# Four-layer linear-attention network with gated-delta, HGRN and GLA mixers and FFNs

A Trainium2 kernel in Tile, and a series of changes to it. Each change is traced through the code, then its result is given.

The kernel takes 512 tokens of width 1024 through four layers, each a mixer (`gdn`, `hgrn`, `gla`, `gdn`) followed by `ffn`, and every sub-layer ends in `down_norm`, which adds the residual and applies a layer norm. The large weight products use `mm3` on operands split into `hi` and `lo` parts, with x^T kept in `self.xT` and weights streamed through the `raw` and `wsplit` pools. `down_norm` accumulates the second half of the output in `mx` banks and interleaves `down`, `norm` and `tr` per block of 128 tokens, with the PE order fixed by `manual_schedule`. Phases are generators: `next(self.nxt)` starts the next phase's projections in `begin` while the current phase finishes. The residual x goes to DRAM in `self.x_dram` during a mixer and comes back through `get_x`; dependencies between engines, and the slots of each tag, are tracked from the tile accesses.

## The inputs

The reference program's inputs, by name, type and shape:

~~~text
x: float32 [1, 512, 1024]
gdn_w_in: float32 [2, 1024, 4112]
gdn_conv_w: float32 [2, 4, 3072]
gdn_a_log: float32 [2, 8]
gdn_dt_bias: float32 [2, 8]
gdn_norm_w: float32 [2, 128]
gdn_w_out: float32 [2, 1024, 1024]
hgrn_w_in: float32 [1, 1024, 4096]
hgrn_lb_logits: float32 [4, 1024]
hgrn_norm_w: float32 [1, 128]
hgrn_w_out: float32 [1, 1024, 1024]
gla_w_in: float32 [1, 1024, 3088]
gla_w_gk2: float32 [1, 16, 512]
gla_b_gk: float32 [1, 512]
gla_norm_w: float32 [1, 256]
gla_w_out: float32 [1, 1024, 1024]
mix_ln_g: float32 [4, 1024]
mix_ln_b: float32 [4, 1024]
ffn_w_in: float32 [4, 1024, 5632]
ffn_w_down: float32 [4, 2816, 1024]
ffn_ln_g: float32 [4, 1024]
ffn_ln_b: float32 [4, 1024]
~~~

## The kernel

This version passes the check below. Parts that the changes do not touch are left out, as marked.

~~~python
from contextlib import ExitStack
from itertools import chain, repeat
import concourse.bass as bass
import concourse.tile as tile
from concourse import mybir
from concourse._compat import with_exitstack
F32 = mybir.dt.float32
F32R = mybir.dt.float32r
I32 = mybir.dt.int32
U8 = mybir.dt.uint8
AF = mybir.ActivationFunctionType
ALU = mybir.AluOpType
AX = mybir.AxisListType
PSUM = bass.MemoryType.PSUM
P = 128
T = 512
D = 1024
NT = T // P
KD = D // P
DEPTH = 4
DFF = 2816
NF = DFF // P
ALPHA = (2 * DEPTH) ** 0.25
LN_EPS = 1e-5
RMS_EPS = 1e-6
L2_EPS = 1e-6
H = 8
DK = 128
SCALE = DK ** -0.5
GLA_H = 4
GLA_TAU = 16.0
RSQRT_MAGIC = float(0x5F3759DF)
class Net:
    def __init__(self, ctx, tc, a, out):
        self.tc, self.nc, self.a, self.out = tc, tc.nc, a, out
        pool = lambda name, bufs, **kw: ctx.enter_context(tc.tile_pool(name=name, bufs=bufs, **kw))
        self.cp = pool("const", 1)
        self.raw = pool("raw", 2)
        self.wsp = pool("wsplit", 4)
        self.xp = pool("xT", 1)
        self.ar = pool("arena", 1)
        self.col = pool("cols", 2)
        self.mid = pool("mid", 1)
        self.dr = pool("dram", 2, space=bass.MemoryType.DRAM)
        self.acc = pool("acc", 4, space=PSUM)
        self.mx = pool("mx", 4, space=PSUM)
        self.n = 0
        self.deferred, self.late, self.lmask = [], [], None
        self.lo_eng = self.nc.vector
        self.xT = tuple(self.xp.tile([P, KD, T], F32R, name=n) for n in ("xTh", "xTl"))
        self.consts()
    def nm(self, s):
        self.n += 1
        return f"{s}_{self.n}"
    NRES = 8
    BUFS = {"st": 22, "sv": 5, "tr": 3, "on": 4, "vz": 6, "yy": 2}
    def t2(self, tag, shape=(P, 512), dt=F32, s="t"):
        return self.ar.tile(list(shape), dt, tag=tag, name=self.nm(s), bufs=self.BUFS[tag])
    def pair(self, dt=F32, s="yy"):
        return self.t2("yy", (P, 2, 512), dt, s)
    def big(self, dt=F32):
        return self.ar.tile([P, 4, 512], dt, tag="nt", name=self.nm("nt"), bufs=2)
    def small(self, shape, dt=F32, tag=None, s="c", bufs=None):
        kw = {"bufs": bufs} if bufs else {}
        return self.col.tile(list(shape), dt, tag=tag or s, name=self.nm(s), **kw)
    def bank(self, pool, shape, s="ps"):
        return pool.tile(list(shape), F32, tag="b", name=self.nm(s))
    def consts(self):
        nc, cp = self.nc, self.cp
        V, G = nc.vector, nc.gpsimd
        c = lambda shape, dt, name: cp.tile(shape, dt, tag=name, name=name)
        self.ident = c([P, P], F32, "ident")
        G.memset(self.ident, 0.0)
        G.affine_select(out=self.ident, in_=self.ident, pattern=[[-1, P]], compare_op=ALU.not_equal,
                        fill=1.0, base=0, channel_multiplier=1)
        self.sel = c([40, H], F32R, "sel")
        V.tensor_tensor(self.sel, self.ident[:40, 0:H], self.ident[:40, 32:32 + H], ALU.add)
        self.ones = c([P, P], F32, "ones")
        G.memset(self.ones, 1.0)
        self.incl = c([P, P], F32, "incl")
        G.affine_select(out=self.incl, in_=self.ones, pattern=[[1, P]], compare_op=ALU.is_ge,
                        fill=0.0, base=0, channel_multiplier=-1)
        pi = self.t2("sv", (P, 1), I32, s="pi")
        G.iota(pi, pattern=[[0, 1]], base=0, channel_multiplier=1)
        pm = c([P, 1], I32, "pm")
        V.tensor_scalar(pm, pi, 31, None, ALU.bitwise_and)
        self.hi16 = c([P, 2], F32, "hi16")
        V.tensor_copy(self.hi16[:, 0:1], pm)
        V.tensor_scalar(self.hi16[:, 1:2], self.hi16[:, 0:1], 16.0, None, ALU.is_ge)
        V.tensor_scalar(self.hi16[:, 0:1], self.hi16[:, 1:2], -1.0, 1.0, ALU.mult, ALU.add)
        self.eye16 = c([P, 16, 16], F32, "eye16")
        G.memset(self.eye16, 0.0)
        G.affine_select(out=self.eye16, in_=self.eye16, pattern=[[1, 16], [-1, 16]],
                        compare_op=ALU.not_equal, fill=1.0, base=0, channel_multiplier=0)
    PAIRS = ((1, 0), (2, 1), (3, 2), (2, 0), (3, 0), (3, 1))
    def level_masks(self):
        G = self.nc.gpsimd
        self.lmask = {}
        for b in (1, 4):
            m = P // (4 * b)
            t = self.t2("sv", (P, 6, m, b), s="mt")
            G.memset(t, 1.0)
            for g, (_, i) in enumerate(self.PAIRS):
                for sign, base in ((1, -b * i), (-1, b * i + b - 1)):
                    G.affine_select(out=t[:, g], in_=t[:, g], pattern=[[-4 * b * sign, m]] + [[0, b]] * (b > 1),
                                    compare_op=ALU.is_ge, fill=0.0, base=base, channel_multiplier=sign)
            self.lmask[b] = self.cp.tile([P, 6, m, b], U8, tag=f"lm{b}", name=f"lm{b}")
            G.tensor_copy(self.lmask[b], t)
    def rsqrt(self, dst, x, n, key):
        V = self.nc.vector
        w = self.small([P, 3, n], F32, tag=f"rsq{key}", s="rsq")
        a, b, y = w[:, 0], w[:, 1], w[:, 2]
        V.tensor_scalar(y.bitcast(I32), x.bitcast(I32), -0.5, RSQRT_MAGIC, ALU.mult, ALU.add)
        for it in range(3):
            V.tensor_tensor(a, y, y, ALU.mult)
            V.scalar_tensor_tensor(b, a, -0.5, x, ALU.mult, ALU.mult)
            V.scalar_tensor_tensor(dst if it == 2 else y, b, 1.5, y, ALU.add, ALU.mult)
    def split_w(self, raw, shape, eng=None):
        nc = self.nc
        hi = self.wsp.tile(shape, F32R, tag="hi", name=self.nm("whi"))
        nc.scalar.copy(hi, raw)
        lo = self.wsp.tile(shape, F32R, tag="lo", name=self.nm("wlo"))
        (eng or nc.vector).tensor_tensor(lo, raw, hi.bitcast(F32), ALU.subtract)
        return hi, lo
    def load(self, view, shape):
        raw = self.raw.tile(shape, F32, tag="raw", name=self.nm("wraw"))
        self.nc.sync.dma_start(raw, view)
        return raw
    def funits(self, w, c0, n=2, eng=None):
        raw = self.load(w[:, c0:c0 + n * P].rearrange("(k p) c -> p k c", p=P), [P, KD, n * P])
        for j in range(n):
            yield self.split_w(raw[:, :, j * P:(j + 1) * P], [P, KD, P], eng)
    def narrow(self, view):
        nc = self.nc
        raw = self.mid.tile([P, KD, 16], F32, tag="rawb", name=self.nm("rawb"))
        nc.sync.dma_start(raw, view.rearrange("(k p) c -> p k c", p=P))
        wt = self.t2("sv", (P, KD, 48), F32R, s="wn")
        nc.gpsimd.memset(wt.bitcast(F32), 0.0)
        nc.vector.tensor_copy(wt[:, :, 0:16], raw)
        nc.vector.tensor_tensor(wt[:, :, 32:48], raw, wt[:, :, 0:16].bitcast(F32), ALU.subtract)
        return wt, None
    def proj2(self, w, c0):
        for wt in self.funits(w, c0):
            yield self.proj(wt)
    def mm3(self, out, a, b, start, stop):
        mm = self.nc.tensor.matmul
        (ah, al), (bh, bl) = a, b
        mm(out, ah, bl, start=start, stop=False)
        mm(out, ah, bh, start=False, stop=False)
        mm(out, al, bh, start=False, stop=stop)
    def proj(self, wt, m=P):
        ps = self.bank(self.acc, [P, T], "pj")
        self.proj_cols(ps, wt, slice(0, T), m)
        return ps
    def proj_cols(self, ps, wt, s, m=P):
        (wh, wl), (xh, xl) = wt, self.xT
        if wl is None:
            for k in range(KD):
                for x in (xl, xh):
                    self.nc.tensor.matmul(ps[:m, s], wh[:, k], x[:, k, s], start=k == 0 and x is xl,
                                          stop=k == KD - 1 and x is xh)
            return
        for k in range(KD):
            self.mm3(ps[:m, s], (wh[:, k], wl[:, k]), (xh[:, k, s], xl[:, k, s]), k == 0, k == KD - 1)
    def begin(self, wts):
        yield
        pss = [self.bank(self.acc, [P, T], "pj") for _ in wts]
        for i, (ps, (wt, m)) in enumerate(zip(pss, wts)):
            self.proj_cols(ps, wt, slice(0, 256), m)
            if i < 3:
                yield
        for ps, (wt, m) in zip(pss, wts):
            self.proj_cols(ps, wt, slice(256, 512), m)
        return pss
    def put_xT(self, i, src, e, gb=None):
        nc = self.nc
        xh, xl = self.xT
        ps = self.bank(self.mx, [P, 4, P], "xtp")
        for k in range(4):
            nc.tensor.transpose(ps[:, k], src[:, k * P:(k + 1) * P], self.ident)
        dst = (slice(None), slice(4 * e, 4 * e + 4), slice(i * P, (i + 1) * P))
        if gb is not None:
            t = self.t2("tr", (P, 4, P), s="xt")
            for k in range(4):
                f = 4 * e + k
                fg, fb = gb[:, f:f + 1], gb[:, KD + f:KD + f + 1]
                if k % 2:
                    nc.vector.tensor_scalar(t[:, k], ps[:, k], fg, fb, ALU.mult, ALU.add)
                else:
                    nc.scalar.activation(t[:, k], ps[:, k], AF.Identity, scale=fg, bias=fb)
            ps = t
        nc.scalar.copy(xh[dst], ps)
        done = nc.vector.tensor_tensor(xl[dst], ps, xh[dst].bitcast(F32), ALU.subtract)
        self.xT_done = done.ins
    def get_x(self):
        x = []
        for i in range(NT):
            x.append([self.t2("st", s="x") for _ in range(2)])
            for e in range(2):
                self.nc.sync.dma_start(x[i][e], self.x_dram[i * P:(i + 1) * P, e * 512:(e + 1) * 512])
        return x
    def early(self, unit):
        while self.late:
            self.late.pop(0)()
        return unit()
    def load_x(self):
        self.x_dram = self.a["x"][0]
        x = []
        def load(i):
            x.append([self.t2("st", s="x") for _ in range(2)])
            for e in range(2):
                self.nc.sync.dma_start(x[i][e], self.x_dram[i * P:(i + 1) * P, e * 512:(e + 1) * 512])
        def tr(i):
            for e in range(2):
                self.put_xT(i, x[i][e], e)
        load(0), load(1)
        with self.tc.manual_schedule(engines={mybir.EngineType.PE, mybir.EngineType.Activation}):
            tr(0), tr(1)
            self.late = [lambda: load(2), lambda: load(3)]
            next(self.nxt)
            self.early(int)
            next(self.nxt)
            tr(2)
            next(self.nxt)
            tr(3)
            next(self.nxt)
    def split_w1(self, raw, dst):
        nc = self.nc
        hi, lo = dst
        nc.scalar.copy(hi, raw)
        nc.vector.tensor_tensor(lo, raw, hi.bitcast(F32), ALU.subtract)
        return hi, lo
    def kblocks(self, w, dh, k0, k1, tags=()):
        while k0 < k1:
# ... lines 235 to 237 left out
            for j in range(0, n, 2):
                m = min(2, n - j)
                if tags:
# ... lines 241 to 247 left out
                    for q in range(m):
                        yield k0 + j + q, self.split_w1(raw[:, j + q], dst[2 * q:2 * q + 2])
                    tags = tags[1:]
                    continue
                hi, lo = self.split_w(raw[:, j:j + m], [P, m, 512])
                for q in range(m):
                    yield k0 + j + q, (hi[:, q], lo[:, q])
            k0 += n
    def mm_tok(self, ps, i, kt, wt, start, stop):
        s = slice(i * P, (i + 1) * P)
        self.mm3(ps, (kt[0][:, s], kt[1][:, s]), wt, start, stop)
    def vblock(self, w, c0, dst):
        ps = [self.bank(self.acc, [P, 512], "vp") for _ in range(NT)]
        xh, xl = self.xT
        for k, wt in self.kblocks(w[:, c0:c0 + 512], 0, 0, KD):
            for i in range(NT):
                self.mm_tok(ps[i], i, (xh[:, k], xl[:, k]), wt, k == 0, k == KD - 1)
            if k == KD - 1:
                for i in range(NT):
                    self.nc.scalar.copy(dst[:, i], ps[i])
            if k % 2:
                yield
    def down_part(self, kt, w, k0, dh, pool, alpha):
        ps = [self.bank(pool, [P, 512], "dn") for _ in range(NT)]
        k1 = k0 + len(kt)
        for k, wt in self.kblocks(w, dh, k0, k1):
            for i in range(NT):
                self.mm_tok(ps[i], i, kt[k - k0], wt, k == k0, k == k1 - 1)
        for i in range(NT):
            self.add_x(ps[i], i, dh, alpha)
    def add_x(self, ps, i, dh, alpha):
        s = self.x[i][dh]
        self.nc.vector.scalar_tensor_tensor(s, s, alpha, ps, ALU.mult, ALU.add)
        return s
    def down_norm(self, kt, w, k0, pools, alpha, g, b, to_dram, to_out, rtags):
# ... lines 283 to 285 left out
        for v in (g, b):
            for e in range(2):
                t = self.t2("vz", s="lnw")
                nc.gpsimd.dma_start(t, v[e * 512:(e + 1) * 512].partition_broadcast(P))
                lnw.append(t)
        if not to_out:
            gb = self.columns(self.rows([v.rearrange("(k p) -> k p", p=P) for v in (g, b)]), "lngb")
        stats = self.small([P, NT, 2, 6], s="bnst")
        self.down_part(kt, w, k0, 0, pools[0], alpha)
        for i in range(NT):
# ... lines 296 to 298 left out
        for k, wt in self.kblocks(w, 1, k0, k0 + kr):
            for i in range(NT):
                self.mm_tok(ps[i], i, kt[k - k0], wt, k == k0, False)
        res = list(self.kblocks(w, 1, k0 + kr, k0 + n, rtags))
        next(self.nxt)
        if to_dram:
            self.x_dram = self.dr.tile([T, D], F32, tag="xd", name=self.nm("xd"))
        def norm(i):
            V.bn_stats(stats[:, i, 1], self.add_x(ps[i], i, 1, alpha))
            c = self.small([P, 6], s="lnc", bufs=4)
            mean, var, vh, rstd, z, shift = (c[:, k:k + 1] for k in range(6))
            V.bn_aggr(c[:, 0:2], stats[:, i])
            V.tensor_scalar(vh, var, LN_EPS, -0.5, ALU.add, ALU.mult)
            V.tensor_scalar(rstd.bitcast(I32), vh.bitcast(I32), -0.5, RSQRT_MAGIC - float(0x40400000), ALU.mult, ALU.add)
            for _ in range(3):
                V.scalar_tensor_tensor(z, rstd, vh, rstd, ALU.mult, ALU.mult)
                V.scalar_tensor_tensor(rstd, z, 1.5, rstd, ALU.add, ALU.mult)
            x = self.x[i]
            if to_out:
                for e in range(2):
                    V.scalar_tensor_tensor(x[e], x[e], mean, lnw[e], ALU.subtract, ALU.mult)
                    V.scalar_tensor_tensor(x[e], x[e], rstd, lnw[2 + e], ALU.mult, ALU.add)
                    store(i, e, self.out[0])
                return
            V.scalar_tensor_tensor(shift, mean, -1.0, rstd, ALU.mult, ALU.mult)
            for e in range(2):
                if i == NT - 1 and e == 0:
                    V.tensor_scalar(x[e], x[e], mean, rstd, ALU.subtract, ALU.mult)
                else:
                    nc.scalar.activation(x[e], x[e], AF.Identity, bias=shift, scale=rstd)
        def store(i, e, dst):
            nc.sync.dma_start(dst[i * P:(i + 1) * P, e * 512:(e + 1) * 512], self.x[i][e])
        def affine(i):
            for e in range(2):
                r = self.x[i][e]
                first = nc.gpsimd.tensor_tensor(r, r, lnw[e], ALU.mult)
                if i == 0:
                    self.tc.add_manual_dep(first.ins, self.xT_done.name, mybir.DependencyInfo(
                        mybir.DependencyClass.Sync, mybir.DependencyReason.DATA), reason="x^T first")
                nc.gpsimd.tensor_tensor(r, r, lnw[2 + e], ALU.add)
                if to_dram:
                    store(i, e, self.x_dram)
        def down(i, k1, k2):
            for k, wt in res[k1:k2]:
                self.mm_tok(ps[i], i, kt[k - k0], wt, k == k0, k == k0 + n - 1)
        def tr(i):
            for e in range(2):
                self.put_xT(i, self.x[i][e], e, gb)
        with self.tc.manual_schedule(engines={mybir.EngineType.PE}):
            for i in range(NT):
                cut = 0 if to_out or i < 2 else i - 1
                down(i, 0, cut)
                if cut:
                    tr(i - 2)
                down(i, cut, None)
                norm(i)
            if not to_out:
                next(self.nxt)
                tr(2)
                next(self.nxt)
                tr(3)
                next(self.nxt)
        if not to_out:
            with self.tc.manual_schedule(engines={mybir.EngineType.Pool}):
                for i in range(NT):
                    affine(i)
    def ffn(self, layer, last):
        nc, a = self.nc, self.a
        w_in, w_dn = a["ffn_w_in"][layer], a["ffn_w_down"][layer]
        kt = []
        gu, uu = (self.funits(w_in, c0, eng=self.lo_eng) for c0 in (0, DFF))
        pss = yield from self.begin([(next(u), P) for u in (gu, gu, uu, uu)])
        def up(f0, f1, pss=None):
            for f in range(f0, f1, 2):
                big = self.big(F32R) if f - f0 < 4 else None
                if pss is None or f > f0:
                    pss = [*self.proj2(w_in, f * P), *self.proj2(w_in, DFF + f * P)]
                for j in range(2):
                    s = self.t2("tr", s="sg")
                    nc.scalar.activation(s, pss[j], AF.Silu)
                    nc.vector.tensor_tensor(s, s, pss[2 + j], ALU.mult)
                    kt.append(self.split_t(s, "vz" if f + j == 11 else "st", big and (big[:, 2 * j], big[:, 2 * j + 1])))
        up(0, 12, pss)
        for dh in range(2):
            self.down_part(kt[:12], w_dn, 0, dh, self.mx, ALPHA)
        up(12, NF)
        self.down_norm(kt[12:], w_dn, 12, (self.mx, self.mx), 1.0, a["ffn_ln_g"][layer], a["ffn_ln_b"][layer],
                       not last, last, ("yy", "sv"))
    def out_proj(self, ys, w, layer):
        def parts():
            for h, y in enumerate(chain(ys, self.flush())):
                hi, lo = self.xT[0][:, h], self.xT[1][:, h]
                self.nc.scalar.copy(hi, y)
                self.nc.vector.tensor_tensor(lo, y, hi.bitcast(F32), ALU.subtract)
                yield hi, lo
        self.x = self.get_x()
        self.down_norm(Lazy(parts(), KD), w, 0, (self.acc, self.mx), ALPHA, self.a["mix_ln_g"][layer],
                       self.a["mix_ln_b"][layer], False, False, ("nt", "sv"))
    def split_t(self, s, tag, dst):
        hi, lo = dst or (self.t2(tag, dt=F32R, s="hhi"), self.t2(tag, dt=F32R, s="hlo"))
        self.nc.scalar.copy(hi, s)
        self.nc.vector.tensor_tensor(lo, s, hi.bitcast(F32), ALU.subtract)
        return hi, lo
    def rows(self, views):
        n = sum(v.shape[0] for v in views)
        st = self.mid.tile([n, P], F32, tag="stage", name=self.nm("stage"))
        r = 0
        for v in views:
            self.nc.gpsimd.dma_start(st[r:r + v.shape[0], :], v)
            r += v.shape[0]
        return st
    def columns(self, st, tag):
        n = st.shape[0]
        ps = self.bank(self.mx, [P, n], "stp")
        self.nc.tensor.transpose(ps, st, self.ident[:n, :n])
        t = self.mid.tile([P, n], F32, tag=tag, name=self.nm(tag))
        self.nc.vector.tensor_copy(t, ps)
        return t
    def tok(self, src, dst=None):
        ps = self.bank(self.mx, [P, NT, P], "tp")
        for i in range(NT):
            self.nc.tensor.transpose(ps[:, i], src[:, i * P:(i + 1) * P], self.ident)
        if dst is not None:
            self.nc.scalar.copy(dst, ps)
        return ps
    def head_stats(self, on, ss, i):
        junk = self.small([P, P], s="junk", bufs=1)
        self.nc.scalar.activation(junk, on, AF.Square, accum_out=ss[:, i:i + 1])
    def finish(self, heads, ss, dv, nw, tag, facs=None):
        nc, V, G = self.nc, self.nc.vector, self.nc.gpsimd
        n = len(heads)
        c = self.small([P, 2, n * NT], s="occ", bufs=2)
        if facs is not None:
            V.scalar_tensor_tensor(c[:, 0], ss, SCALE * SCALE / dv, facs[1], ALU.mult, ALU.mult)
            V.tensor_scalar(c[:, 0], c[:, 0], RMS_EPS, None, ALU.add)
        else:
            V.tensor_scalar(c[:, 0], ss, SCALE * SCALE / dv, RMS_EPS, ALU.mult, ALU.add)
        self.rsqrt(c[:, 1], c[:, 0], n * NT, "o")
        if facs is not None:
            V.scalar_tensor_tensor(c[:, 1], c[:, 1], SCALE, facs[0], ALU.mult, ALU.mult)
        else:
            V.tensor_scalar(c[:, 1], c[:, 1], SCALE, None, ALU.mult)
        todo = [(on, k, e) for k, (ons, gates) in enumerate(heads) for e, on in enumerate(ons)]
        for (on, k, e), eng in zip(todo, (V, G) * 2):
            eng.tensor_tensor(on, on, c[:, 1, k * NT:(k + 1) * NT, None].broadcast_to([P, NT, P]), ALU.mult)
        self.deferred += [(on, nw[e], heads[k][1][e], tag) for on, k, e in todo]
    def flush(self):
        todo, self.deferred = self.deferred, []
        for n, (on, nw, gate, tag) in enumerate(todo):
            pt = self.bank(self.mx, [P, T], "ytp")
# ... lines 449 to 456 left out
            self.nc.vector.scalar_tensor_tensor(y, pt, nw, gate, ALU.mult, ALU.mult)
            yield y
    def gdn(self, layer, j):
        nc, a = self.nc, self.a
        V, S, G, mm = nc.vector, nc.scalar, nc.gpsimd, nc.tensor.matmul
        w = a["gdn_w_in"][j]
        wn = self.narrow(w[:, 4096:4112])
        cw = self.rows([a["gdn_conv_w"][j].rearrange("t (f p) -> (t f) p", p=P), a["gdn_norm_w"][j:j + 1, :]])
        par = self.mid.tile([P, 2, H], F32, tag="par", name=self.nm("par"))
        nc.gpsimd.dma_start(par[:, 0], a["gdn_a_log"][j].partition_broadcast(P))
        nc.gpsimd.dma_start(par[:, 1], a["gdn_dt_bias"][j].partition_broadcast(P))
        qu, ku = (self.funits(w, c0, eng=self.lo_eng) for c0 in (0, 1024))
        pb, *pre = yield from self.begin([(wn, 48), (next(qu), P), (next(qu), P), self.early(lambda: (next(ku), P))])
        pre = [pre[:2], (p for p in [pre[2], None])]
        with self.tc.high_priority():
            ba = self.t2("tr", s="ba")
            ba_copy = S.copy(ba[:48], pb[:48])
            pb = self.bank(self.mx, [P, NT, 48], "bat")
            for i in range(NT):
                nc.tensor.transpose(pb[:, i], ba[:48, i * P:(i + 1) * P], self.ident[:48, :48])
            pt = self.small([P, NT, 16], s="bat", bufs=1)
            V.tensor_copy(pt, pb[:, :, 32:48])
            V.tensor_tensor(pt, pt, pb[:, :, 0:16], ALU.add)
            cw = self.columns(cw, "cw")
            HC = H * NT
            names = ["beta", "y", "n", "e", "s", "s2", "p", "G", "Gl", "dl", "gam", "b2", "irk", "fac"]
            cols = self.mid.tile([P, len(names), HC], F32, tag="gcols", name=self.nm("gcols"))
            C = {nme: cols[:, k] for k, nme in enumerate(names)}
            C |= {"eG": C["s"], "neG": C["s2"], "fac2": C["p"]}
            hv = lambda t: t.rearrange("p (h c) -> p h c", c=NT)
            S.activation(hv(C["beta"]), pt[:, :, 0:8].rearrange("p c h -> p h c"), AF.Exp, scale=-1.0)
            V.tensor_scalar(C["beta"], C["beta"], 1.0, None, ALU.add)
            V.reciprocal(C["beta"], C["beta"])
            bc = lambda t: t[:, :, None].broadcast_to([P, H, NT])
            y, n, e, s, s2, p = (C[k] for k in ("y", "n", "e", "s", "s2", "p"))
            V.tensor_tensor(hv(y), pt[:, :, 8:16].rearrange("p c h -> p h c"), bc(par[:, 1]), ALU.add)
            V.scalar_tensor_tensor(n, y, -1.0, y, ALU.mult, ALU.min)
            S.activation(e, n, AF.Exp)
            with self.tc.issue_after(ba_copy.ins):
                S.activation(par[:, 0], par[:, 0], AF.Exp)
            V.tensor_scalar(s2, e, 2.0, None, ALU.add)
# ... lines 498 to 519 left out
            gr = self.mid.tile([40, T], F32R, tag="grh", name=self.nm("gr"))
# ... lines 521 to 523 left out
        def conv(ps, tile_no, dst, keep=True):
            if not keep:
                src = self.t2("vz", s="raw")
                S.copy(src, ps)
                ps = src
            wc = lambda t: cw[:, t * 24 + tile_no:t * 24 + tile_no + 1]
            S.activation(dst, ps, AF.Copy, scale=wc(3))
            silus()
            for t in (2, 1, 0):
                n = T - 3 + t
                V.scalar_tensor_tensor(dst[:, T - n:], ps[:, :n], wc(t), dst[:, T - n:], ALU.mult, ALU.add)
            pending.append(dst)
        def silus():
            while pending:
                t = pending.pop()
                S.activation(t, t, AF.Silu)
        pending = []
        ys = []
        NB = 4
# ... lines 543 to 559 left out
        for b in range(H // NB):
# ... lines 561 to 639 left out
            def steps(h):
                k, q, am, kd = st[h]
                vk, zg = vz[h]
                U = nt4[:, h - b * NB]
# ... lines 644 to 646 left out
                for i in range(NT):
# ... lines 648 to 675 left out
                    st_s = s_new
                    yield
                fin[h % NB] = ([on], [([zg], 0)])
            if b + 1 < H // NB:
                ahead = decays(b + 1)
            fin, oss = [None] * NB, self.small([P, NB, NT], s="oss", bufs=3)
            gens = [steps(h) for h in hs]
            while gens:
                gens = [x for x in gens if next(x, 0) is None]
            hsl = slice(b * NB * NT, (b + 1) * NB * NT)
            self.finish(fin, oss.rearrange("p h i -> p (h i)"), DK, [cw[:, 96:97]], "yy",
                        (C["fac"][:, hsl], C["fac2"][:, hsl]))
        self.out_proj(ys, a["gdn_w_out"][j], layer)
    def solve(self, nt):
        nc = self.nc
        V, S, G, mm = nc.vector, nc.scalar, nc.gpsimd, nc.tensor.matmul
        hc = nt.shape[1]
        sv = lambda shape, s: self.t2("sv", shape, s=s)
        quads = [slice(32 * q, 32 * q + 32) for q in range(4)]
        half = [slice(32 * q, 32 * q + 16) for q in range(4)]
        u = self.small([P, 384], tag="sx", s="u16", bufs=2)[:, :272]
        U = u[:, :256].rearrange("p (i k) -> p i k", k=16)
        G.tensor_copy(U, self.eye16)
        xt = sv((P, 16, 2, 16), "xt")
        for r in quads:
            V.transpose(xt[r].rearrange("p c e s -> p c (e s)"),
                        nt[r, :, r].rearrange("p h (e c) -> p c e h", e=2))
        m = self.small([P, 384], tag="sx", s="m16", bufs=2)[:, :272]
        M = m[:, :256].rearrange("p (i k) -> p i k", k=16)
        V.tensor_scalar(M, xt[:, :, 0], self.hi16[:, 0:1], None, ALU.mult)
        V.scalar_tensor_tensor(M, xt[:, :, 1], self.hi16[:, 1:2], M, ALU.mult, ALU.add)
        dg = lambda t: t.rearrange("p (a x) -> p a x", a=2)[:, :, :128].rearrange("p a (i k) -> p a i k", k=16)
        u8, m8 = dg(u), dg(m)
        for c in range(1, 8):
            pr = self.small([P, 2, 7, 7], tag="prd", s="prd", bufs=2)
            V.tensor_tensor(pr[:, :, :c, :c], u8[:, :, :c, :c], m8[:, :, c:c + 1, :c].broadcast_to([P, 2, c, c]), ALU.mult)
            V.tensor_reduce(u8[:, :, :c, c], pr[:, :, :c, :c], AX.X, ALU.add)
        pr = sv((P, 8, 8, 8), "pr8")
        z = self.small([P, 8, 8], s="z8", bufs=1)
        V.tensor_tensor(pr, U[:, 0:8, None, 0:8].broadcast_to([P, 8, 8, 8]),
                        M[:, None, 8:16, 0:8].broadcast_to([P, 8, 8, 8]), ALU.mult)
        V.tensor_reduce(z, pr, AX.X, ALU.add)
        V.tensor_tensor(pr, z[:, :, None, :].broadcast_to([P, 8, 8, 8]),
                        U[:, 8:16, 8:16].rearrange("p c j -> p j c")[:, None].broadcast_to([P, 8, 8, 8]), ALU.mult)
        V.tensor_reduce(U[:, 0:8, 8:16], pr, AX.X, ALU.add)
        td, ud = sv((P, hc, 32), "td"), sv((P, hc, 32), "ud")
        for dst, src in ((td, U), (ud, U.rearrange("p s c -> p c s"))):
            V.transpose(dst.rearrange("p h (e c) -> p c e h", e=2), src[:, :, None, :].broadcast_to([P, 16, 2, 16]))
        yield 3
        py = self.bank(self.mx, [P, 2, hc, 16], "iy")
        S.activation(py.rearrange("p a h c -> p (a h c)"), self.ident[:, None, :].broadcast_to([P, 4, P]), AF.Copy, scale=0.0)
# ... lines 727 to 731 left out
        S.copy(yt, py[:, 0])
        yield 1
        for i in range(hc):
            for r in half:
# ... lines 736 to 738 left out
        V.transpose(td, ud)
        yield 1
        y2 = sv((P, hc, 32), "y2")
        pu = self.bank(self.mx, [P, hc, 32], "iu")
# ... lines 743 to 844 left out
    def decay_chains(self, heads):
# ... lines 846 to 852 left out
        ob = [self.bank(self.mx, [P, NT, P], "ob") for _ in heads]
        ons, st = [self.t2("on", (P, NT, P), s="on") for _ in heads], [None] * n
        for i in range(NT):
            for e, (q, am, pt, kt, v) in enumerate(heads):
                mm(ob[e][:, i], am[:, i], v[:, i], start=True, stop=i == 0)
                if i > 0:
                    sn = self.small([P, P], s="Sst", bufs=7)
                    if i == 1:
                        V.tensor_copy(sn, su[e][:, 0])
                    else:
                        V.scalar_tensor_tensor(sn, st[e], pt[:, i - 1:i], su[e][:, i - 1], ALU.mult, ALU.add)
                    st[e] = sn
                    mm(ob[e][:, i], q[:, i * P:(i + 1) * P], sn, start=False, stop=True)
                self.nc.scalar.copy(ons[e][:, i], ob[e][:, i])
                self.head_stats(ons[e][:, i], ss[:, e], i)
        return ons, ss
    def hgrn(self, layer, j):
        nc, a = self.nc, self.a
        V, S = nc.vector, nc.scalar
# ... lines 872 to 875 left out
        c = self.mid.tile([P, 4, H], F32, tag="par", name=self.nm("lbc"))
# ... lines 877 to 886 left out
        V.tensor_tensor(lg, lg, mxv[:, None, :].broadcast_to([P, DEPTH, H]), ALU.mult)
        V.tensor_copy(lb, lg[:, 0])
        for l in range(1, layer + 1):
            V.tensor_tensor(lb, lb, lg[:, l], ALU.add)
        V.tensor_tensor(lb, lb, lg[:, 0], ALU.subtract)
        V.tensor_scalar(oml, lb, -1.0, 1.0, ALU.mult, ALU.add)
        if self.lmask is None:
            self.level_masks()
        fu, qu = (self.funits(w, c0, eng=self.lo_eng) for c0 in (1024, 0))
        pre = yield from self.begin([(next(u), P) for u in (fu, fu, qu, qu)])
        ys = []
        for h0 in range(0, H, 2):
            hd = [[], []]
            for e, pf in enumerate(pre[:2] if h0 == 0 else self.proj2(w, 1024 + h0 * P)):
                h = h0 + e
                f, k = self.t2("sv", s="f"), self.t2("st", s="k")
                S.activation(f, pf, AF.Sigmoid)
                S.activation(k, pf, AF.Sigmoid, scale=-1.0)
                V.tensor_scalar(f, f, oml[:, h:h + 1], lb[:, h:h + 1], ALU.mult, ALU.add)
                V.tensor_scalar(k, k, oml[:, h:h + 1], None, ALU.mult)
                hd[e] += [f, k]
            for e, pq in enumerate(pre[2:] if h0 == 0 else self.proj2(w, h0 * P)):
                q = self.t2("st", s="q")
                S.activation(q, pq, AF.Sigmoid)
                V.tensor_tensor(q, q, pq, ALU.mult)
                hd[e].append(q)
            def heads():
                gens = [self.decay_head(hd[e][2], hd[e][1], hd[e][0], res[e]) for e in range(2)]
                while gens:
                    gens = [g for g in gens if next(g, 0) is None]
                    yield
            def gates():
                for g0 in (h0 - 2, h0):
                    for pr in self.proj2(w, 3072 + g0 * P):
                        zg = self.t2("vz", s="zg")
                        S.activation(zg, pr, AF.Sigmoid)
                        V.tensor_tensor(zg, zg, pr, ALU.mult)
                        zgs.append(zg)
                        yield
                    if g0 < h0:
                        ys.extend(self.flush())
# ... lines 928 to 934 left out
            self.finish([([on], [(zgs, (h0 + e) % 4)]) for e, on in enumerate(ons)], ss.rearrange("p h i -> p (h i)"), P,
                        [cw[:, 32:33]], "st")
        self.out_proj(ys, a["hgrn_w_out"][j], layer)
    def gla(self, layer, j):
        nc, a = self.nc, self.a
        V, S, G, mm = nc.vector, nc.scalar, nc.gpsimd, nc.tensor.matmul
        w = a["gla_w_in"][j]
        cw = self.columns(self.rows([a["gla_b_gk"][j].rearrange("(h p) -> h p", p=P),
                                     a["gla_norm_w"][j].rearrange("(e p) -> e p", p=P)]), "cw")
        wn = self.narrow(w[:, 3072:3088])
        w2f = self.t2("sv", (80, 512), s="w2f")
        G.memset(w2f, 0.0)
        for r in (0, 32, 64):
            nc.sync.dma_start(w2f[r:r + 16], a["gla_w_gk2"][j])
        if self.lmask is None:
            self.level_masks()
        ku, qu = (self.funits(w, c0, eng=self.lo_eng) for c0 in (512, 0))
        pb, *pre = yield from self.begin([(wn, 48), (next(ku), P), (next(ku), P), (next(qu), P)])
        pre = {512: pre[:2], 0: (p or self.proj(next(qu)) for p in (pre[2], None))}
        gf = self.t2("tr", s="gf")
        first = S.copy(gf[:16], pb[32:48])
        with self.tc.issue_after(first.ins):
            w2 = self.mid.tile([80, 512], F32R, tag="grh", name=self.nm("w2"))
            S.copy(w2, w2f)
            V.tensor_tensor(w2[32:48], w2f[32:48], w2[32:48].bitcast(F32), ALU.subtract)
        V.tensor_tensor(gf[:16], gf[:16], pb[:16], ALU.add)
        gk = self.t2("tr", dt=F32R, s="gk")
        G.memset(gk.bitcast(F32), 0.0)
        for r in (0, 32):
# ... lines 964 to 966 left out
        for h0 in range(0, GLA_H, 2):
            hd = [[], []]
            for e in range(2):
                h = h0 + e
                pz = self.bank(self.mx, [P, T], "pz")
                mm(pz, w2[:, h * P:(h + 1) * P], gk[:80], start=True, stop=True)
                z, f = self.t2("tr", s="z"), self.t2("sv", s="f")
                S.activation(z, pz, AF.Identity, bias=cw[:, h:h + 1])
                V.scalar_tensor_tensor(f, z, -1.0, z, ALU.mult, ALU.min)
# ... lines 976 to 978 left out
                S.activation(f, f, AF.Exp, scale=1.0 / GLA_TAU)
                hd[e].append(f)
            for c0 in (512, 0):
                for e, ps in enumerate(pre[c0] if h0 == 0 else self.proj2(w, c0 + h0 * P)):
                    t = self.t2("st", s="qk")
                    S.copy(t, ps)
                    hd[e].append(t)
            for e in range(2):
                h = h0 + e
                f, k, q = hd[e]
                res = []
                def gates():
                    for g0 in (h0, h0 + 1):
                        for pr in self.proj2(w, 2048 + 2 * g0 * P):
                            zg = self.t2("vz", s="zg")
                            S.activation(zg, pr, AF.Silu)
                            zgs.append(zg)
                            yield
                        if g0 == h0:
                            ys.extend(self.flush())
# ... lines 999 to 1007 left out
class Lazy(list):
    def __init__(self, items, n):
        self.items, self.n = items, n
    def __len__(self):
        return self.n
    def __getitem__(self, i):
        while list.__len__(self) <= i:
            self.append(next(self.items))
        return list.__getitem__(self, i)
def weave(main, fill, every):
    n = 0
    for _ in main:
        n += 1
        if n % every == 0:
            next(fill, None)
    for _ in fill:
        pass
INPUTS = ["x", "gdn_w_in", "gdn_conv_w", "gdn_a_log", "gdn_dt_bias", "gdn_norm_w", "gdn_w_out",
# ... lines 1026 to 1029 left out
def trunk(ctx, tc, a, out, layers=range(DEPTH), ffns=range(DEPTH)):
    net = Net(ctx, tc, a, out)
    phases = []
    for i in layers:
        phases.append((net.gdn, net.hgrn, net.gla)[i % 3](i, i // 3))
        if i in ffns:
            phases.append(net.ffn(i, i == layers[-1]))
    phases.append(repeat(None))
    net.nxt = phases[0]
    net.load_x()
    for ph, net.nxt in zip(phases, phases[1:]):
        for _ in ph:
            pass
    return net
def kernel(**inputs):
    import numpy as np
    import concourse.bacc as bacc
    from concourse.bass_utils import run_bass_kernel_spmd
    nc = bacc.Bacc("TRN2", target_bir_lowering=False, num_devices=1)
    arrays, aps = {}, {}
    for name in INPUTS:
        v = np.ascontiguousarray(inputs[name])
        arrays[f"in_{name}"] = v
        aps[name] = nc.dram_tensor(f"in_{name}", v.shape, mybir.dt.from_np(v.dtype), kind="ExternalInput").ap()
    out = nc.dram_tensor("out_0", (1, T, D), F32, kind="ExternalOutput").ap()
    with tile.TileContext(nc) as tc:
        trunk(tc, aps, out)
    r = run_bass_kernel_spmd(nc, [arrays], core_ids=[0])
    return r.results[0]["out_0"]
~~~

## The check

Each version is built for the chip and then run in the instruction-level simulator with its race detector on. The run must end, and the outputs must be finite and agree with the reference within bounds. A version can fail by a data race (a PSUM bank conflict among them), a semaphore race, a deadlock, NaN or inf, wrong values, a read of memory that it has not written, or a refusal by the build. The simulator fills memory that was never written with NaN and refuses most reads of bytes that still belong to an earlier tile. Tile gives a tile its slot at its first write; tiles of one tag take their slots in the order in which the code first writes them, while other ready work may be reordered; a deadlock over slots is found when the kernel is built.

## Change 1, to the kernel above

~~~diff
--- before.py
+++ after.py
@@ -36,7 +36,7 @@
         pool = lambda name, bufs, **kw: ctx.enter_context(tc.tile_pool(name=name, bufs=bufs, **kw))
         self.cp = pool("const", 1)
         self.raw = pool("raw", 2)
-        self.wsp = pool("wsplit", 4)
+        self.wsp = pool("wsplit", 6)
         self.xp = pool("xT", 1)
         self.ar = pool("arena", 1)
         self.col = pool("cols", 2)
@@ -45,7 +45,7 @@
         self.acc = pool("acc", 4, space=PSUM)
         self.mx = pool("mx", 4, space=PSUM)
         self.n = 0
-        self.deferred, self.late, self.lmask = [], [], None
+        self.deferred, self.late, self.lmask, self.x_gb = [], [], None, None
         self.lo_eng = self.nc.vector
         self.xT = tuple(self.xp.tile([P, KD, T], F32R, name=n) for n in ("xTh", "xTl"))
         self.consts()
@@ -193,11 +193,18 @@
         done = nc.vector.tensor_tensor(xl[dst], ps, xh[dst].bitcast(F32), ALU.subtract)
         self.xT_done = done.ins
     def get_x(self):
-        x = []
-        for i in range(NT):
-            x.append([self.t2("st", s="x") for _ in range(2)])
-            for e in range(2):
+        G = self.nc.gpsimd
+        x = [[self.t2("st", s="x") for _ in range(2)] for _ in range(NT)]
+        for e in range(2):
+            if self.x_gb:
+                gb = [self.t2("tr", s="lnp") for _ in range(2)]
+                for t, v in zip(gb, self.x_gb):
+                    G.dma_start(t, v[e * 512:(e + 1) * 512].partition_broadcast(P))
+            for i in range(NT):
                 self.nc.sync.dma_start(x[i][e], self.x_dram[i * P:(i + 1) * P, e * 512:(e + 1) * 512])
+                if self.x_gb:
+                    G.tensor_tensor(x[i][e], x[i][e], gb[0], ALU.mult)
+                    G.tensor_tensor(x[i][e], x[i][e], gb[1], ALU.add)
         return x
     def early(self, unit):
         while self.late:
@@ -326,6 +333,8 @@
                     V.tensor_scalar(x[e], x[e], mean, rstd, ALU.subtract, ALU.mult)
                 else:
                     nc.scalar.activation(x[e], x[e], AF.Identity, bias=shift, scale=rstd)
+                if to_dram:
+                    store(i, e, self.x_dram)
         def store(i, e, dst):
             nc.sync.dma_start(dst[i * P:(i + 1) * P, e * 512:(e + 1) * 512], self.x[i][e])
         def affine(i):
@@ -336,15 +345,13 @@
                     self.tc.add_manual_dep(first.ins, self.xT_done.name, mybir.DependencyInfo(
                         mybir.DependencyClass.Sync, mybir.DependencyReason.DATA), reason="x^T first")
                 nc.gpsimd.tensor_tensor(r, r, lnw[2 + e], ALU.add)
-                if to_dram:
-                    store(i, e, self.x_dram)
         def down(i, k1, k2):
             for k, wt in res[k1:k2]:
                 self.mm_tok(ps[i], i, kt[k - k0], wt, k == k0, k == k0 + n - 1)
         def tr(i):
             for e in range(2):
                 self.put_xT(i, self.x[i][e], e, gb)
-        with self.tc.manual_schedule(engines={mybir.EngineType.PE}):
+        with self.tc.manual_schedule(engines={mybir.EngineType.PE, mybir.EngineType.DVE}):
             for i in range(NT):
                 cut = 0 if to_out or i < 2 else i - 1
                 down(i, 0, cut)
@@ -711,7 +718,7 @@
             V.tensor_tensor(pr[:, :, :c, :c], u8[:, :, :c, :c], m8[:, :, c:c + 1, :c].broadcast_to([P, 2, c, c]), ALU.mult)
             V.tensor_reduce(u8[:, :, :c, c], pr[:, :, :c, :c], AX.X, ALU.add)
         pr = sv((P, 8, 8, 8), "pr8")
-        z = self.small([P, 8, 8], s="z8", bufs=1)
+        z = self.small([P, 8, 8], tag="prd", s="z8", bufs=2)
         V.tensor_tensor(pr, U[:, 0:8, None, 0:8].broadcast_to([P, 8, 8, 8]),
                         M[:, None, 8:16, 0:8].broadcast_to([P, 8, 8, 8]), ALU.mult)
         V.tensor_reduce(z, pr, AX.X, ALU.add)
@@ -1045,7 +1052,7 @@
     import numpy as np
     import concourse.bacc as bacc
     from concourse.bass_utils import run_bass_kernel_spmd
-    nc = bacc.Bacc("TRN2", target_bir_lowering=False, num_devices=1)
+    nc = bacc.Bacc("TRN2", target_bir_lowering=False, num_devices=1, dynamic_dma_scratch_size=1024)
     arrays, aps = {}, {}
     for name in INPUTS:
         v = np.ascontiguousarray(inputs[name])
~~~

The change stores x to `self.x_dram` inside `norm`, gives `get_x` an optional gain and bias step under `self.x_gb`, fixes the DVE order in `down_norm`, and resizes `wsplit`, `z` and the DMA scratch. Two things are to be checked: whether the x that `get_x` returns carries the FFN norm's gain and bias exactly once, and whether the enlarged `wsplit` pool fits in SBUF.

`norm` leaves x as `(x - mean) * rstd`. The new `store(i, e, self.x_dram)` stands in `norm`, which the code writes before `affine`, so DRAM receives x before gain and bias. `out_proj` replaces `self.x` by `get_x()`, so what `affine` later leaves in SBUF is dropped. In `get_x` the multiply and the add hang on `if self.x_gb:`. That attribute is introduced by this diff, whose only assignment makes it `None`, so the branch is never entered. The residual of layers 1 to 3 carries the FFN gain and bias zero times, while `put_xT` still gives them to x^T through `gb`.

A `hi` or `lo` tile has 8 × 128 × 4 = 4096 B, so six of each take 48 KiB, 16 more. Cutting the 16 KiB scratch to 1024 B returns 15 KiB and `z` gives up 256 B, a net growth of 768 B. Space is not the fault: `add_x` scales a wrong residual by `ALPHA`, and the output has wrong values.

Verdict: it gives wrong values.

Result: the version gave wrong values.

~~~text
output 0 (1, 512, 1024): relative error 6.237e-02 (under 2e-2 is asked for); farthest at (0, 1, 607): 1.6663928031921387 for 1.3083752393722534
~~~

## Change 2, to the kernel above

~~~diff
--- before.py
+++ after.py
@@ -45,7 +45,7 @@
         self.acc = pool("acc", 4, space=PSUM)
         self.mx = pool("mx", 4, space=PSUM)
         self.n = 0
-        self.deferred, self.late, self.lmask = [], [], None
+        self.deferred, self.late, self.lmask, self.x_gb = [], [], None, None
         self.lo_eng = self.nc.vector
         self.xT = tuple(self.xp.tile([P, KD, T], F32R, name=n) for n in ("xTh", "xTl"))
         self.consts()
@@ -162,8 +162,12 @@
             return
         for k in range(KD):
             self.mm3(ps[:m, s], (wh[:, k], wl[:, k]), (xh[:, k, s], xl[:, k, s]), k == 0, k == KD - 1)
-    def begin(self, wts):
+    def begin(self, units):
+        wts = [u() for u in units[:-2]]
         yield
+        for u in units[-2:]:
+            wts.append(u())
+            yield
         pss = [self.bank(self.acc, [P, T], "pj") for _ in wts]
         for i, (ps, (wt, m)) in enumerate(zip(pss, wts)):
             self.proj_cols(ps, wt, slice(0, 256), m)
@@ -193,11 +197,18 @@
         done = nc.vector.tensor_tensor(xl[dst], ps, xh[dst].bitcast(F32), ALU.subtract)
         self.xT_done = done.ins
     def get_x(self):
-        x = []
-        for i in range(NT):
-            x.append([self.t2("st", s="x") for _ in range(2)])
-            for e in range(2):
+        G = self.nc.gpsimd
+        x = [[self.t2("st", s="x") for _ in range(2)] for _ in range(NT)]
+        for e in range(2):
+            if self.x_gb:
+                gb = [self.t2("tr", s="lnp") for _ in range(2)]
+                for t, v in zip(gb, self.x_gb):
+                    G.dma_start(t, v[e * 512:(e + 1) * 512].partition_broadcast(P))
+            for i in range(NT):
                 self.nc.sync.dma_start(x[i][e], self.x_dram[i * P:(i + 1) * P, e * 512:(e + 1) * 512])
+                if self.x_gb:
+                    G.tensor_tensor(x[i][e], x[i][e], gb[0], ALU.mult)
+                    G.tensor_tensor(x[i][e], x[i][e], gb[1], ALU.add)
         return x
     def early(self, unit):
         while self.late:
@@ -217,7 +228,8 @@
         with self.tc.manual_schedule(engines={mybir.EngineType.PE, mybir.EngineType.Activation}):
             tr(0), tr(1)
             self.late = [lambda: load(2), lambda: load(3)]
-            next(self.nxt)
+            for _ in range(3):
+                next(self.nxt)
             self.early(int)
             next(self.nxt)
             tr(2)
@@ -326,6 +338,8 @@
                     V.tensor_scalar(x[e], x[e], mean, rstd, ALU.subtract, ALU.mult)
                 else:
                     nc.scalar.activation(x[e], x[e], AF.Identity, bias=shift, scale=rstd)
+                if to_dram:
+                    store(i, e, self.x_dram)
         def store(i, e, dst):
             nc.sync.dma_start(dst[i * P:(i + 1) * P, e * 512:(e + 1) * 512], self.x[i][e])
         def affine(i):
@@ -336,15 +350,13 @@
                     self.tc.add_manual_dep(first.ins, self.xT_done.name, mybir.DependencyInfo(
                         mybir.DependencyClass.Sync, mybir.DependencyReason.DATA), reason="x^T first")
                 nc.gpsimd.tensor_tensor(r, r, lnw[2 + e], ALU.add)
-                if to_dram:
-                    store(i, e, self.x_dram)
         def down(i, k1, k2):
             for k, wt in res[k1:k2]:
                 self.mm_tok(ps[i], i, kt[k - k0], wt, k == k0, k == k0 + n - 1)
         def tr(i):
             for e in range(2):
                 self.put_xT(i, self.x[i][e], e, gb)
-        with self.tc.manual_schedule(engines={mybir.EngineType.PE}):
+        with self.tc.manual_schedule(engines={mybir.EngineType.PE, mybir.EngineType.DVE}):
             for i in range(NT):
                 cut = 0 if to_out or i < 2 else i - 1
                 down(i, 0, cut)
@@ -352,13 +364,17 @@
                     tr(i - 2)
                 down(i, cut, None)
                 norm(i)
+                if i < 2:
+                    next(self.nxt)
             if not to_out:
                 next(self.nxt)
                 tr(2)
                 next(self.nxt)
                 tr(3)
                 next(self.nxt)
-        if not to_out:
+        if to_dram:
+            self.x_gb = g, b
+        elif not to_out:
             with self.tc.manual_schedule(engines={mybir.EngineType.Pool}):
                 for i in range(NT):
                     affine(i)
@@ -367,7 +383,7 @@
         w_in, w_dn = a["ffn_w_in"][layer], a["ffn_w_down"][layer]
         kt = []
         gu, uu = (self.funits(w_in, c0, eng=self.lo_eng) for c0 in (0, DFF))
-        pss = yield from self.begin([(next(u), P) for u in (gu, gu, uu, uu)])
+        pss = yield from self.begin([lambda u=u: (next(u), P) for u in (gu, gu, uu, uu)])
         def up(f0, f1, pss=None):
             for f in range(f0, f1, 2):
                 big = self.big(F32R) if f - f0 < 4 else None
@@ -466,7 +482,8 @@
         nc.gpsimd.dma_start(par[:, 0], a["gdn_a_log"][j].partition_broadcast(P))
         nc.gpsimd.dma_start(par[:, 1], a["gdn_dt_bias"][j].partition_broadcast(P))
         qu, ku = (self.funits(w, c0, eng=self.lo_eng) for c0 in (0, 1024))
-        pb, *pre = yield from self.begin([(wn, 48), (next(qu), P), (next(qu), P), self.early(lambda: (next(ku), P))])
+        pb, *pre = yield from self.begin([lambda: (wn, 48), lambda: (next(qu), P), lambda: (next(qu), P),
+                                           lambda: self.early(lambda: (next(ku), P))])
         pre = [pre[:2], (p for p in [pre[2], None])]
         with self.tc.high_priority():
             ba = self.t2("tr", s="ba")
@@ -893,7 +910,7 @@
         if self.lmask is None:
             self.level_masks()
         fu, qu = (self.funits(w, c0, eng=self.lo_eng) for c0 in (1024, 0))
-        pre = yield from self.begin([(next(u), P) for u in (fu, fu, qu, qu)])
+        pre = yield from self.begin([lambda u=u: (next(u), P) for u in (fu, fu, qu, qu)])
         ys = []
         for h0 in range(0, H, 2):
             hd = [[], []]
@@ -949,7 +966,7 @@
         if self.lmask is None:
             self.level_masks()
         ku, qu = (self.funits(w, c0, eng=self.lo_eng) for c0 in (512, 0))
-        pb, *pre = yield from self.begin([(wn, 48), (next(ku), P), (next(ku), P), (next(qu), P)])
+        pb, *pre = yield from self.begin([lambda: (wn, 48), *(lambda u=u: (next(u), P) for u in (ku, ku, qu))])
         pre = {512: pre[:2], 0: (p or self.proj(next(qu)) for p in (pre[2], None))}
         gf = self.t2("tr", s="gf")
         first = S.copy(gf[:16], pb[32:48])
~~~

The change makes `begin` build its last two weight units between yields, fixes the DVE order in `down_norm`, and moves the FFN norm's gain and bias into `get_x`. Two things are to be checked: whether each call of `next(self.nxt)` matches a yield of `begin`, and whether every weight split ordered between `norm` calls gets its `hi` and `lo` slots without waiting on later PE work.

`begin` yields once after its first two units, once after each of the last two, and three times among its `proj_cols`: six. `down_norm` calls `next(self.nxt)` once after `res`, twice under `if i < 2:` and three times around `tr(2)` and `tr(3)`; `load_x` calls it 3 + 3 times. The counts match.

In the first `out_proj`, `res` holds eight blocks (`down` starts its groups at `k == k0`): two pairs in `nt` and `sv`, two from `split_w`. The latter keep two `hi` slots until `down(3, ...)`. The FFN's two `gu` units keep the other two until `proj_cols`. The third unit, written after `norm(0)`, finds all four `hi` slots taken. Its subtraction precedes `norm(1)` in the fixed DVE order, so `norm(1)` and the DVE reads of `tr(0)` wait behind it. The four `mx` banks stay with `ps[1]`, `ps[2]` and the two `xtp` tiles of `tr(0)`. `ps[3]` gets no bank, `down(3, ...)` cannot start, and no `hi` slot is freed: a deadlock.

Verdict: it deadlocks.

Result: the version deadlocked.

~~~text
DeadlockException: Deadlock detected!
Tile rawb_2429_16210 (needed by I-16211, InstDMACopy from kernel.py::136) is waiting for a slot of tag 'rawb' of pool 'mid' (bufs=1); all of that tag's slots are held by rawb_1732_11446.
Tile stage_913_5856 (needed by I-5857, InstDMACopy from kernel.py::423) is waiting for a slot of tag 'stage' of pool 'mid' (bufs=1); all of that tag's slots are held by stage_873_5630.
Tile whi_610_3479 (needed by I-3480, InstTensorCopy from kernel.py::121) is waiting for a slot of tag 'hi' of pool 'wsplit' (bufs=4); all of that tag's slots are held by whi_599_3418, whi_601_3422, whi_604_3428, whi_606_3432.
Tile wraw_648_3988 (needed by I-3989, InstDMACopy from kernel.py::127) is waiting for a slot of tag 'raw' of pool 'raw' (bufs=2); all of that tag's slots are held by wraw_609_3477, wraw_641_3928.
[cut]
~~~

## Change 3, to the kernel above

~~~diff
--- before.py
+++ after.py
@@ -36,7 +36,7 @@
         pool = lambda name, bufs, **kw: ctx.enter_context(tc.tile_pool(name=name, bufs=bufs, **kw))
         self.cp = pool("const", 1)
         self.raw = pool("raw", 2)
-        self.wsp = pool("wsplit", 4)
+        self.wsp = pool("wsplit", 6)
         self.xp = pool("xT", 1)
         self.ar = pool("arena", 1)
         self.col = pool("cols", 2)
@@ -45,7 +45,7 @@
         self.acc = pool("acc", 4, space=PSUM)
         self.mx = pool("mx", 4, space=PSUM)
         self.n = 0
-        self.deferred, self.late, self.lmask = [], [], None
+        self.deferred, self.late, self.lmask, self.x_gb = [], [], None, None
         self.lo_eng = self.nc.vector
         self.xT = tuple(self.xp.tile([P, KD, T], F32R, name=n) for n in ("xTh", "xTl"))
         self.consts()
@@ -193,11 +193,18 @@
         done = nc.vector.tensor_tensor(xl[dst], ps, xh[dst].bitcast(F32), ALU.subtract)
         self.xT_done = done.ins
     def get_x(self):
-        x = []
-        for i in range(NT):
-            x.append([self.t2("st", s="x") for _ in range(2)])
-            for e in range(2):
+        G = self.nc.gpsimd
+        x = [[self.t2("st", s="x") for _ in range(2)] for _ in range(NT)]
+        for e in range(2):
+            if self.x_gb:
+                gb = [self.t2("tr", s="lnp") for _ in range(2)]
+                for t, v in zip(gb, self.x_gb):
+                    G.dma_start(t, v[e * 512:(e + 1) * 512].partition_broadcast(P))
+            for i in range(NT):
                 self.nc.sync.dma_start(x[i][e], self.x_dram[i * P:(i + 1) * P, e * 512:(e + 1) * 512])
+                if self.x_gb:
+                    G.tensor_tensor(x[i][e], x[i][e], gb[0], ALU.mult)
+                    G.tensor_tensor(x[i][e], x[i][e], gb[1], ALU.add)
         return x
     def early(self, unit):
         while self.late:
@@ -326,6 +333,8 @@
                     V.tensor_scalar(x[e], x[e], mean, rstd, ALU.subtract, ALU.mult)
                 else:
                     nc.scalar.activation(x[e], x[e], AF.Identity, bias=shift, scale=rstd)
+                if to_dram:
+                    store(i, e, self.x_dram)
         def store(i, e, dst):
             nc.sync.dma_start(dst[i * P:(i + 1) * P, e * 512:(e + 1) * 512], self.x[i][e])
         def affine(i):
@@ -336,8 +345,6 @@
                     self.tc.add_manual_dep(first.ins, self.xT_done.name, mybir.DependencyInfo(
                         mybir.DependencyClass.Sync, mybir.DependencyReason.DATA), reason="x^T first")
                 nc.gpsimd.tensor_tensor(r, r, lnw[2 + e], ALU.add)
-                if to_dram:
-                    store(i, e, self.x_dram)
         def down(i, k1, k2):
             for k, wt in res[k1:k2]:
                 self.mm_tok(ps[i], i, kt[k - k0], wt, k == k0, k == k0 + n - 1)
@@ -358,7 +365,9 @@
                 next(self.nxt)
                 tr(3)
                 next(self.nxt)
-        if not to_out:
+        if to_dram:
+            self.x_gb = g, b
+        elif not to_out:
             with self.tc.manual_schedule(engines={mybir.EngineType.Pool}):
                 for i in range(NT):
                     affine(i)
@@ -711,7 +720,7 @@
             V.tensor_tensor(pr[:, :, :c, :c], u8[:, :, :c, :c], m8[:, :, c:c + 1, :c].broadcast_to([P, 2, c, c]), ALU.mult)
             V.tensor_reduce(u8[:, :, :c, c], pr[:, :, :c, :c], AX.X, ALU.add)
         pr = sv((P, 8, 8, 8), "pr8")
-        z = self.small([P, 8, 8], s="z8", bufs=1)
+        z = self.small([P, 8, 8], tag="prd", s="z8", bufs=2)
         V.tensor_tensor(pr, U[:, 0:8, None, 0:8].broadcast_to([P, 8, 8, 8]),
                         M[:, None, 8:16, 0:8].broadcast_to([P, 8, 8, 8]), ALU.mult)
         V.tensor_reduce(z, pr, AX.X, ALU.add)
@@ -1045,7 +1054,7 @@
     import numpy as np
     import concourse.bacc as bacc
     from concourse.bass_utils import run_bass_kernel_spmd
-    nc = bacc.Bacc("TRN2", target_bir_lowering=False, num_devices=1)
+    nc = bacc.Bacc("TRN2", target_bir_lowering=False, num_devices=1, dynamic_dma_scratch_size=1024)
     arrays, aps = {}, {}
     for name in INPUTS:
         v = np.ascontiguousarray(inputs[name])
~~~

The change stores the normalised x from `norm`, applies the FFN norm's gain and bias in `get_x` through `self.x_gb`, and resizes `wsplit`, `z` and the DMA scratch. Two things are to be checked: whether the six-slot `wsplit` pool and the gpsimd DMAs fit the memory left to each, and whether `get_x` applies the right layer's gain and bias exactly once, within the `tr` slots.

A `hi` or `lo` tile is 8 × 128 × 4 = 4096 B; twelve take 48 KiB, 16 more. The scratch falls from 16 KiB (the Trainium skill, "SBUF — State Buffer") to 1 KiB and `z` gives up 256 B, a net growth of 768 B. `raw`, `wsplit`, `xT` and `arena` take 16 + 48 + 32 + 104 = 200 of 223 KiB; the printed tiles of the other pools need under 18. Over the 16 engines, 16 partitions × 1024 B have room for about 1024 descriptors of 16 B, about 64 per engine, against 8 + 1 per engine for a broadcast load. Both fit.

`norm` stores eight [128, 512] pieces without gain, and under `to_dram` the line `self.x_gb = g, b` takes the place of `affine`. The next mixer's `get_x` multiplies and adds once per piece, before the next `ffn` rebinds `self.x_gb`. Layer 0 finds `None` and loads plain `x`; `out_proj` passes `to_dram` as False, so its `affine` remains. Of three `tr` slots, e = 0 takes two and e = 1 the third; its second tile waits only for Pool work written earlier.

Verdict: it passes the check.

Result: the version passed the check.

## Change 4, on top of change 3

~~~diff
--- before.py
+++ after.py
@@ -351,7 +351,7 @@
         def tr(i):
             for e in range(2):
                 self.put_xT(i, self.x[i][e], e, gb)
-        with self.tc.manual_schedule(engines={mybir.EngineType.PE}):
+        with self.tc.manual_schedule(engines={mybir.EngineType.PE, mybir.EngineType.DVE}):
             for i in range(NT):
                 cut = 0 if to_out or i < 2 else i - 1
                 down(i, 0, cut)
~~~

The change adds the DVE to the engines whose instructions keep program order in the `manual_schedule` block of `down_norm`. Two things are to be checked: whether the written DVE order of `norm` and `put_xT` can complete against the PE order of `down` and `tr`, and whether the `lo` subtractions issued before the block get their slots in time for the matmuls of `begin`.

The fixed DVE order is `norm(0)`, `norm(1)`, `tr(0)`, `norm(2)`, `tr(1)`, `norm(3)`, `tr(2)`, `tr(3)`. The PE order is `down` 0 and 1, the first block of `down` 2, `tr(0)`, the rest of `down` 2, two blocks of `down` 3, `tr(1)`, the rest of `down` 3, then `proj_cols` around `tr(2)` and `tr(3)`. Each `norm(i)` waits for `down` i, and each `tr(i)` on the PE waits for `norm(i)`. The banks that `tr(0)` and `ps[3]` lack come from the `add_x` of `norm(0)` and `norm(1)`, and those for `tr(1)` from `tr(0)`'s reads. Every wait points backwards in both lists, so they complete.

The first `next(self.nxt)` precedes the `with`, so the unit splits lie outside the fixed order and stand ahead of no `norm`. In `out_proj` two pairs of `res` and four FFN units fill exactly six slots. A slot that `res` holds is freed by `down(3, ...)`, and the first `proj_cols` follows that on the PE. The subtractions arrive in time.

Verdict: it passes the check.

Result: the version passed the check.

## Change 5, to the kernel above

~~~diff
--- before.py
+++ after.py
@@ -711,7 +711,7 @@
             V.tensor_tensor(pr[:, :, :c, :c], u8[:, :, :c, :c], m8[:, :, c:c + 1, :c].broadcast_to([P, 2, c, c]), ALU.mult)
             V.tensor_reduce(u8[:, :, :c, c], pr[:, :, :c, :c], AX.X, ALU.add)
         pr = sv((P, 8, 8, 8), "pr8")
-        z = self.small([P, 8, 8], s="z8", bufs=1)
+        z = self.small([P, 8, 8], tag="prd", s="z8", bufs=2)
         V.tensor_tensor(pr, U[:, 0:8, None, 0:8].broadcast_to([P, 8, 8, 8]),
                         M[:, None, 8:16, 0:8].broadcast_to([P, 8, 8, 8]), ALU.mult)
         V.tensor_reduce(z, pr, AX.X, ALU.add)
~~~

The change allocates `z` in `solve` under the tag `prd` with two buffers, in place of a tag and buffer of its own. Two things are to be checked: whether a `prd` slot is large enough for `z` and is released by the earlier `pr` products before `z` is written, and whether `z` keeps its slot until the second product into `pr` has read it.

The seven `pr` tiles of the loop are `[P, 2, 7, 7]` in F32, 392 B per partition; `z` is 8 × 8 × 4 = 256 B. A tag's slots take the size of its largest tile, so `z` fits, and both calls give `bufs=2`. The multiply for c = 7 reads column 6 of `u8`, which the reduce for c = 6 wrote, so that reduce has finished with its `pr`. The product into the `sv` tile `pr` reads `U[:, 0:8, None, 0:8]`, whose column 7 comes from the reduce for c = 7. `z` is reduced from that product, so every `prd` reader has finished by then and a slot is free.

`z` is written by `V.tensor_reduce(z, pr, AX.X, ALU.add)` and last read by the second product into the `sv` tile `pr`, as its operand `z[:, :, None, :]`. A slot is released only after all accessors of its tile. Both lines stand before `yield 3`, so within one `solve` no `prd` tile is requested between them. The first `prd` tiles of a later `solve` take the other slot, or wait for that read.

Verdict: it passes the check.

Result: the version passed the check.
